# A change to a kernel

A Trainium2 kernel in raw Bass. Each change is traced through the code before it is run; then its result is given, and at the end why.

## The inputs

From the reference program:

~~~python
D_MODEL = 2048
BATCH = 1
SEQ = 256
DEPTH = 1
MEM_LEN = 256
MEM_HEADS = 4
MEM_HEAD_DIM = D_MODEL // MEM_HEADS
BLOCK_Q = 128
SB_HEADS = 8
SB_HEAD_DIM = D_MODEL // 16
SB_WIDTH = SB_HEADS * SB_HEAD_DIM
DIFF_HEADS = 8
DIFF_V_DIM = D_MODEL // 16
DIFF_QK_DIM = DIFF_V_DIM // 2
DIFF_Q_WIDTH = DIFF_HEADS * 2 * DIFF_QK_DIM
DIFF_WIDTH = DIFF_HEADS * DIFF_V_DIM
MIX_WIDTH = SB_WIDTH + DIFF_WIDTH
IN_SPLITS = (SB_WIDTH, SB_WIDTH, SB_WIDTH, DIFF_Q_WIDTH, DIFF_Q_WIDTH, DIFF_WIDTH)
IN_WIDTH = sum(IN_SPLITS)
ROPE_DIM = DIFF_QK_DIM // 4
ROPE_THETA = 500000.0
PEER_HEADS = 8
N_KEYS = 128
N_EXPERTS = N_KEYS * N_KEYS
PEER_TOPK = 16
PEER_QUERY_DIM = 256
PEER_HALF = PEER_QUERY_DIM // 2
PEER_TOKEN_BLOCK = 128
LN_EPS = 1e-5
RMS_EPS = 1e-6
DEEPNORM_ALPHA = (2 * DEPTH) ** 0.25
DEEPNORM_BETA = (8 * DEPTH) ** -0.25
kernel_name = "hybrid_stickbreak_diffattn_peer_deepnorm"
_drawn_inputs = setup_inputs
def setup_inputs(seed: int = 0) -> dict:
    key = jax.random.key(seed)
    ks = jax.random.split(key, 24)
    f32 = jnp.float32
    beta = DEEPNORM_BETA
    nrm = lambda k, shape: jax.random.normal(k, shape, dtype=f32)
    col_scale = jnp.concatenate([jnp.ones((2 * SB_WIDTH,), f32), beta * jnp.ones((SB_WIDTH,), f32),
                                 jnp.ones((2 * DIFF_Q_WIDTH,), f32), beta * jnp.ones((DIFF_WIDTH,), f32)])
    mkv_scale = jnp.concatenate([jnp.ones((D_MODEL,), f32), beta * jnp.ones((D_MODEL,), f32)])
    return {
        "x": nrm(ks[0], (BATCH, SEQ, D_MODEL)),
        "mem": nrm(ks[1], (BATCH, MEM_LEN, D_MODEL)),
        "w_in": nrm(ks[2], (DEPTH, D_MODEL, IN_WIDTH)) * (D_MODEL ** -0.5) * col_scale,
        "sb_norm_gain": 1.0 + 0.02 * nrm(ks[3], (DEPTH, SB_HEADS, SB_HEAD_DIM)),
        "df_lambda": 0.1 * nrm(ks[4], (DEPTH, 4, DIFF_QK_DIM)),
        "df_subln_gain": 1.0 + 0.02 * nrm(ks[5], (DEPTH, DIFF_V_DIM)),
        "w_o": nrm(ks[6], (DEPTH, MIX_WIDTH, D_MODEL)) * (MIX_WIDTH ** -0.5) * beta,
        "ln1_gain": 1.0 + 0.02 * nrm(ks[7], (DEPTH, D_MODEL)),
        "ln1_bias": 0.02 * nrm(ks[8], (DEPTH, D_MODEL)),
        "w_mq": nrm(ks[9], (DEPTH, D_MODEL, D_MODEL)) * (D_MODEL ** -0.5),
        "w_mkv": nrm(ks[10], (DEPTH, D_MODEL, 2 * D_MODEL)) * (D_MODEL ** -0.5) * mkv_scale,
        "w_mo": nrm(ks[11], (DEPTH, D_MODEL, D_MODEL)) * (D_MODEL ** -0.5) * beta,
        "ln2_gain": 1.0 + 0.02 * nrm(ks[12], (DEPTH, D_MODEL)),
        "ln2_bias": 0.02 * nrm(ks[13], (DEPTH, D_MODEL)),
        "w_pq": nrm(ks[14], (DEPTH, D_MODEL, PEER_HEADS * PEER_QUERY_DIM)) * (D_MODEL ** -0.5),
        "peer_sub_keys": nrm(ks[15], (DEPTH, 2, N_KEYS, PEER_HALF)) * (PEER_HALF ** -0.5),
        "peer_u": nrm(ks[16], (DEPTH, N_EXPERTS, D_MODEL)) * (D_MODEL ** -0.5),
        "peer_v": nrm(ks[17], (DEPTH, N_EXPERTS, D_MODEL)) * beta,
        "ln3_gain": 1.0 + 0.02 * nrm(ks[18], (DEPTH, D_MODEL)),
        "ln3_bias": 0.02 * nrm(ks[19], (DEPTH, D_MODEL)),
    }
def setup_inputs(seed=0):
    import zlib
    import numpy as np
    out = dict(_drawn_inputs(seed))
    spreads = {}
    factors = {'df_lambda': 3.234,
     'ln3_gain': 23.036,
     'ln3_bias': 23.541,
     'df_subln_gain': 2.676,
     'sb_norm_gain': 2.927}
    for name, (base, spread) in spreads.items():
        noise = np.random.default_rng([zlib.crc32(name.encode()), seed]).standard_normal(out[name].shape)
        drawn = base * np.exp(spread * noise) if base else spread * noise
        out[name] = __import__('jax').numpy.asarray(drawn.astype(out[name].dtype))
    for name, factor in factors.items():
        out[name] = (out[name] * factor).astype(out[name].dtype)
    return out
~~~

## The kernel

This version passes the check below. Parts that the changes do not touch are left out, as marked.

~~~python
import math
from collections import namedtuple
from contextlib import ExitStack
import concourse.bass as bass
from concourse import mybir
F32 = mybir.dt.float32
F32R = mybir.dt.float32r
U32 = mybir.dt.uint32
ALU = mybir.AluOpType
ACT = mybir.ActivationFunctionType
AX_X = mybir.AxisListType.X
P = 128
BANK = 512
# ... lines 14 to 19 left out
class Steps:
    def __init__(self, eng, sem):
        self.eng, self.sem, self.base, self.n = eng, sem, 0, 0
# ... lines 23 to 25 left out
    def wait(self, but=0):
        self.eng.wait_ge(self.sem, self.base + self.n - but)
    def enter(self, i, per):
        self.start, self.per = self.base + self.n, per
        self.base, self.n = self.start + i * per, 0
    def leave(self, times):
        assert self.n == self.per, (self.n, self.per)
        self.base, self.n = self.start + times * self.per, 0
def layer_program(nc, x, mem, w_in, sb_gain, df_lambda, df_gain, w_o, ln1_g, ln1_b, w_mq, w_mkv,
                  w_mo, ln2_g, ln2_b, w_pq, sub_keys, peer_u, peer_v, ln3_g, ln3_b, rope, out):
    D = x.shape[2]
    NT = x.shape[1] // P
    T = NT * P
    KB = D // P
    SK = 2
    NS = KB // SK
    NP = D // BANK
    SBH, DH = sb_gain.shape[1], sb_gain.shape[2]
    SBW = SBH * DH
    QD = df_lambda.shape[2]
    ROT = rope.shape[1] // 2
    PH = w_pq.shape[2] // (2 * P)
    NKEY = sub_keys.shape[2]
# ... lines 49 to 51 left out
    SB_SCALE, DF_SCALE, M_SCALE = DH ** -0.5, QD ** -0.5, (D // MH) ** -0.5
    assert (P, T, KB, NP) == (DH, 2 * P, 16, 4) and NKEY == P and PH == SBH == 8
    x_rows = x[0].rearrange("(t p) n -> p t n", p=P)
    mem_rows = mem[0].rearrange("(t p) n -> p t n", p=P)
# ... lines 56 to 62 stand in the diff
        def sb(name, cols, dt=F32):
            return ctx.enter_context(nc.sbuf_tensor(name, [P, cols], dt))
        def sem(name):
            return ctx.enter_context(nc.semaphore(name))
        RC = NT * D
        RAW, SPLIT = 8, 4
        SC = SK * BANK
        base = -(-nc.sbuf_base // 32) * 32
        TEMPS = 5632
# ... lines 72 to 76 left out
        HOME = {n: RING + s * RC for s, n in enumerate((2, 4, 6, 0, 1, 3, 5))}
        TA = RING + 7 * RC
        r0, r1, r2, r3, r4, r5, r6 = [at(f"region{n}", HOME[n], RC) for n in range(7)]
        p0, p1, p3, p4 = [at(f"parts{n}", HOME[n], RC, F32R) for n in (0, 1, 3, 4)]
        ring = at("weight_ring", 0, RING)
        ta = at("temps", TA, TEMPS)
# ... lines 83 to 87 left out
        before, neg_after, neg_ones = [masks[:, n * P:(n + 1) * P] for n in range(3)]
# ... lines 89 to 96 left out
        def mixed_rest(k):
            kind, b, hh = k // SBH, k % SBH // 2, k % 2
# ... lines 99 to 111 left out
        mem_in, mv, key_scores = rows(r6), rows(r6), rows(r6)
        def slots(r, n, first=0):
            return [r[:, (first + s) * SC:(first + s + 1) * SC] for s in range(n)]
        raw, w_hi, w_lo = slots(ring, RAW), slots(split_ring, SPLIT), slots(split_ring, SPLIT, SPLIT)
        UW = KB // 2 * P
        US = 3
# ... lines 118 to 138 stand in the diff
        u_hi = [at(f"u_hi{s}", HOME[5] + (2 * US + s) * UW, UW, F32R) for s in range(US)]
        xw = r0
# ... lines 141 to 147 stand in the diff
        e_hi, e_lo = [[ta_parts[:, 4096 + (2 * n + s) * T:4096 + (2 * n + s + 1) * T] for s in range(2)]
                      for n in range(2)]
        g_ring = [ta[:, 5120 + s * T:5120 + (s + 1) * T] for s in range(2)]
# ... lines 151 to 158 stand in the diff
            return [(slice((2 * q + n) * T, (2 * q + n + 1) * T), 2 * (q % 2) + n) for n in range(2)]
        ident = sb("ident", P)
        rope_cs = sb("rope_cs", NT * 2 * ROT)
        dfg = sb("dfg", DH)
        keysT = sb("keysT", 2 * NKEY)
        iota = sb("iota", TOPK)
        small = sb("small", 128)
        token = sb("token", NT * PH)
        idx_all = sbg[:, 0:NT * P].bitcast(U32)
# ... lines 168 to 174 stand in the diff
        k_st = ta[:, 0:512]
        df_st = ta[:, 512:1536].rearrange("p (t q c) -> p t q c", t=NT, q=2)
        ZC = 3 * P
        e_z = [ta[:, 1536 + n * ZC:1536 + (n + 1) * ZC] for n in range(2)]
        sp_z = [ta[:, 2304 + n * ZC:2304 + (n + 1) * ZC] for n in range(2)]
        sb_n = ta[:, 1536:2048].rearrange("p (b c) -> p b c", b=4)
# ... lines 181 to 191 left out
        def search_temps(r, c):
            def f(first, cols):
                return r[:, c + first:c + first + cols]
            ints = f(1216, 80).bitcast(U32)
            return Temps(sc=f(1296, 256), left=f(0, 256), cand=f(256, 256), cand_left=f(512, 256), hot=f(0, 512),
# ... lines 197 to 203 stand in the diff
        lam_s = small[:, 1:3]
        lam_e = small[:, 3:5]
# ... lines 206 to 219 left out
        pool_step, dve_step, act_step = sem("pool_step"), sem("dve_step"), sem("act_step")
# ... lines 221 to 234 left out
        z_landed, gb_landed = sem("z_landed"), sem("gb_landed")
# ... lines 236 to 241 left out
        spilled, x2_landed = sem("spilled"), sem("x2_landed")
# ... lines 243 to 245 left out
        u_landed = [sem(f"u_landed{s}") for s in range(US)]
        u_turned, u_hi_ready, u_lo_ready, u_used = sem("u_turned"), sem("u_hi_ready"), sem("u_lo_ready"), sem("u_used")
        gelu_ready = sem("gelu_ready")
        g_landed, e_scaled = [sem(f"g_landed{s}") for s in range(2)], sem("e_scaled")
# ... lines 250 to 258 stand in the diff
        PS = 2 * NS
        IN_PAIRS = w_in.shape[2] // (2 * BANK)
        MKV0 = IN_PAIRS
        WO0 = MKV0 + w_mkv.shape[2] // (2 * BANK)
# ... lines 263 to 271 left out
        def _(sp):
            def load_x(qs):
                for q in qs:
                    cols = slice(q * BANK, (q + 1) * BANK)
                    sp.dma_start(x_in[:, :, cols], x_rows[:, :, cols]).then_inc(x_landed[q], 16)
            def load_pair(w, i, pair, first=False):
                for j in range(PS):
                    if not (first and j < RAW):
                        sp.wait_ge(lo_ready, pair * PS + (j + 1 - RAW))
                    cols = w[0][:, bass.ds(i * 2 * BANK + (j // NS) * BANK, BANK)]
                    src = cols.rearrange("(s k p) n -> s p k n", s=NS, p=P)[j % NS]
                    dst = raw[j % RAW].rearrange("p (k n) -> p k n", k=SK)
                    sp.dma_start(dst, src).then_inc(w_landed[j % RAW], 16)
# ... lines 285 to 288 left out
            sp.dma_start(mem_in, mem_rows).then_inc(mem_landed, 16)
# ... lines 290 to 294 left out
            def load_query_weights(pair, js):
                rows_of = w_pq[0].rearrange("(m q k s) n -> m q s k n", m=2, q=4, k=KB // 2)
                for j in js:
                    sp.wait_ge(lo_ready, (PQ0 + pair) * PS + (j + 1 - RAW))
                    m, k = j % NS // 4, SK * (j % 4)
                    cols = slice((2 * pair + j // NS) * BANK, (2 * pair + j // NS + 1) * BANK)
                    for q in range(4):
                        dst = raw[j % RAW][32 * q:32 * q + 32, :].rearrange("p (k n) -> p k n", k=SK)
                        sp.dma_start(dst, rows_of[m][q][:, k:k + SK, cols]).then_inc(w_landed[j % RAW], 16)
            load_query_weights(0, range(12))
            sp.wait_ge(x_ready, 2 * NP)
            sp.dma_start(x2_dram, r5[:, :]).then_inc(spilled, 16)
            for c in range(8):
                dst = picked_dram.rearrange("t (c k s) -> t c k s", c=8, s=32)[:, c]
                sp.dma_start(dst, by_mixed(x2[P - PICKED:P, 1, :])[:, c // 4, :, c % 4]).then_inc(spilled, 16)
            load_query_weights(0, range(12, PS))
            load_query_weights(1, range(PS))
            def load_u(i, h, slot):
                src = peer_u[0][bass.ds(i * P, P), h * (D // 2):(h + 1) * (D // 2)]
                src = src.rearrange("(c r) (q x) -> q r c x", c=4, q=4)
                for q in range(4):
                    dst = u_raw[slot][32 * q:32 * q + 32, :].rearrange("p (c x) -> p c x", c=4)
                    sp.dma_start(dst, src[q]).then_inc(u_landed[slot], 16)
            sp.wait_ge(spilled, 16 * 9)
            sp.wait_ge(turned, 32)
            for u in range(US):
                load_u(u // 2, u % 2, u)
            for u in range(US, 8):
                sp.wait_ge(u_turned, u - US + 1)
                load_u(u // 2, u % 2, u % US)
            with sp.Fori(0, (UNITS - 8) // 6 - 0) as n:
                for k in range(6):
                    u = 8 + k
                    sp.wait_ge(u_turned, n * 6 + (u - US + 1))
                    load_u(n * 3 + u // 2, u % 2, u % US)
            for u in range(8 + (UNITS - 8) // 6 * 6, UNITS):
                sp.wait_ge(u_turned, u - US + 1)
                load_u(u // 2, u % 2, u % US)
            def load_gates(i, b):
                sp.dma_start(g_ring[b][:, 0:ET], gates_by_expert[bass.ds(i * P, P), 0:ET]).then_inc(g_landed[b], 16)
            def load_v(i, b, first=False):
# ... lines 336 to 351 stand in the diff
                    sp.wait_ge(e_scaled, i * 2 + (b - 1))
                    load_gates(i * 2 + b, b)
                    load_v(i * 2 + b, b)
            for n in range(2 * NT):
                t, cols = n // 2, slice(n % 2 * D // 2, (n % 2 + 1) * D // 2)
                sp.wait_ge(y_ready, n + 1)
                sp.dma_start(out_rows[:, t, cols], y_out[:, t, cols]).then_inc(y_stored, 16)
            sp.wait_ge(y_stored, 16 * 2 * NT)
        @block.tensor
        def _(pe):
# ... lines 362 to 369 left out
            def slices(kind, js, pair, acts, par, spare):
                b0 = 2 * par
                for j in js:
# ... lines 373 to 376 left out
                    for k in range(SK):
                        kk = j % NS * SK + k
                        a_hi, a_lo = acts[0][kk], acts[1][kk]
                        first, last = kk == 0, kk == KB - 1
# ... lines 381 to 560 left out
            def native_unit(i, h, slot, b):
                pe.wait_ge(u_turned, i * 2 + (h + 1))
                for k in range(KB // 2):
                    kk = h * (KB // 2) + k
# ... lines 565 to 572 stand in the diff
                    for n, (u, x) in enumerate(((u_hi[slot], x2T[0]), (u_hi[slot], x2T[1]), (u_lo[slot], x2T[0]))):
                        m = nc.tensor.matmul(ps[:, b, 0:ET], u[:, c], x[kk][:, 0:ET], start=kk == 0 and n == 0,
                                             stop=kk == KB - 1 and n == 2)
                m.then_inc(u_used, 1)
            def plain_block(i, b):
# ... lines 578 to 603 stand in the diff
                    m = nc.tensor.matmul(ps[:, 4 * t + q, :], e[:, c], v, start=first and n == 0, stop=False,
                                         skip_group_check=True)
                return m
            def last_block(i, b):
                pe.wait_ge(e_lo_ready, i + 1)
                for t in range(NT):
# ... lines 610 to 613 left out
                    m.then_inc(v_used, 2)
            def mix_block(i, b, first=False):
                for q in range(4):
                    if q == 0:
                        pe.wait_ge(e_lo_ready, i + 1)
                    if first and q == 0:
                        pe.wait_ge(pad_set, 1)
                    if first and q == 1:
                        pe.wait_ge(gelu_ready, NKEY + HELD)
# ... lines 623 to 625 left out
                    m.then_inc(v_used, 1)
            pe.wait_ge(gelu_ready, NKEY - 1 + HELD)
# ... lines 628 to 633 left out
            pe.wait_ge(fold_set, 5)
            pe.wait_ge(line_used, LINES)
# ... lines 636 to 640 left out
        def _(act):
# ... lines 642 to 644 left out
            act.dma_start(lam_in, df_lambda[0].rearrange("a d -> (a d)").partition_broadcast(P)).then_inc(small_landed, 16)
            act.dma_start(sbg[:, :], sb_gain[0].rearrange("h d -> (h d)").partition_broadcast(P)).then_inc(small_landed, 16)
            act.dma_start(dfg[:, :], df_gain[0].partition_broadcast(P)).then_inc(small_landed, 16)
# ... lines 648 to 702 left out
            def attention_body(b, kind):
# ... lines 704 to 728 left out
                dst, width = (r5, 2 * BANK) if kind == "cols" else (mv, BANK)
# ... lines 730 to 783 left out
            nc.scalar.activation(keysT[:, :], ps[:, 7, 0:2 * NKEY], ACT.Copy).then_inc(keysT_copied, 1)
            copy_turned_whole(p1, 24, [xw[:, g * 2 * T:(g + 1) * 2 * T] for g in range(8)])
            def copy_scores(n, tk, panels=NP):
                act.wait_ge(ks_copied, panels + CREDIT)
                nc.scalar.activation(tk.sc, r6[:, bass.ds(n * 2 * NKEY, 2 * NKEY)], ACT.Copy).then_inc(sc_ready, 1)
            def gate_exps(n, tk):
                act.wait_ge(top_ready, n + 1)
                nc.scalar.activation(tk.ntop, tk.top[:, 0:1], ACT.Copy, scale=-1.0).then_inc(ntop_ready, 1)
                act.wait_ge(ntop_ready, n + 1)
                nc.scalar.activation(tk.top, tk.top, ACT.Exp, bias=tk.ntop, accum_out=tk.gsum).then_inc(gexp_ready, 1)
            def gate_shares(n, tk):
                act.wait_ge(gexp_ready, n + 1)
                act.wait_ge(gsum_ready, n + 1)
                nc.scalar.activation(gate_all[:, bass.ds(n * TOPK, TOPK)], tk.top, ACT.Copy, scale=tk.gsum).then_inc(gate_ready, 1)
            for i in range(NP // 2):
# ... lines 799 to 808 left out
                if i == 0:
                    split_hi(PQ0, range(4, 11))
                    take_queries(0)
                    split_hi(PQ0, [11])
                    take_scores(0)
                    copy_scores(0, tk_first, 1)
                    split_hi(PQ0, range(12, 19))
                    take_queries(1)
                    split_hi(PQ0, [19])
                    take_scores(1)
                    gate_exps(0, tk_first)
                    copy_scores(1, tk_first, 1)
                    split_hi(PQ0, range(20, 23))
                    gate_shares(0, tk_first)
                    split_hi(PQ0, [23])
                else:
                    split_hi(PQ0 + i, range(8, 11))
                    take_queries(0)
                    split_hi(PQ0 + i, [11])
                    take_scores(0)
                    gate_exps(1, tk_first)
                    split_hi(PQ0 + i, range(12, 16))
                    gate_shares(1, tk_first)
                    take_queries(1)
                    take_scores(1)
            def take_hidden(i, b):
                act.wait_ge(u_used, i * 2 + 2)
                nc.scalar.activation(E[:, bass.ds(i * ET, ET)], ps[:, b, 0:ET], ACT.Gelu).then_inc(gelu_ready, 1)
            def unit_hi(u, slot):
                act.wait_ge(u_turned, u + 1)
                nc.scalar.activation(u_hi[slot][:, :], u_t[slot][:, :], ACT.Copy).then_inc(u_hi_ready, 1)
            act.preload_act_table_set("gelu_and_others")
            for m in range(DENSE):
                n = m + EARLY
                last = m == DENSE - 1
                copy_scores(n, tk_first)
                for b in range(3):
                    take_hidden(m * 3 + b, b)
                    if b == 1:
                        gate_exps(n, tk_first)
                        if last:
                            for u in range(NATIVE, NATIVE + 2):
                                unit_hi(u, u % US)
# ... lines 852 to 874 stand in the diff
                for b in range(3):
                    for h in range(2):
                        unit_hi(n * 6 + (done + 3 + 2 * b + h), (2 * b + h) % US)
                    take_hidden(n * 3 + (done // 2 + b), b)
            unit_hi(UNITS - 1, (UNITS - 1) % US)
            take_hidden(NKEY - 2, (NKEY - 2) % 3)
            def expert_parts(i, b, first=False):
                act.wait_ge(e_scaled, i + 1)
                if not first:
                    act.wait_ge(v_used, i * 4 - 4)
                nc.scalar.activation(e_hi[b][:, 0:ET], E[:, bass.ds(i * ET, ET)], ACT.Copy).then_inc(e_hi_ready, 1)
            def v_part(i, pair, b, q, first=False):
                if q % 2 == 0:
                    act.wait_ge(v_landed[2 * b + q // 2], pair * 16 + 16)
                if not first:
                    act.wait_ge(v_used, i * 4 + (q - 3))
# ... lines 891 to 898 left out
            act.wait_ge(u_turned, UNITS)
            v_part(0, 0, 0, 0, first=True)
            act.wait_ge(u_used, UNITS - 1)
            expert_parts(0, 0, True)
            v_part(0, 0, 0, 1, first=True)
            take_hidden(NKEY - 1, (NKEY - 1) % 3)
            expert_parts(1, 1, True)
            for q in range(2, 4):
                v_part(0, 0, 0, q, first=True)
            v_parts(0, 1)
# ... lines 909 to 915 stand in the diff
                    v_parts(pair, b)
            v_parts(NKEY // 2 - 1, 0)
            v_parts(NKEY // 2 - 1, 1, last=True)
        @block.gpsimd
        def _(pool):
# ... lines 921 to 948 left out
            def power(src, dst, nth):
                pool.wait_ge(ms_ready, nth)
                nc.gpsimd.tensor_tensor(dst, src, nhalf, ALU.pow).then_inc(rms_ready, 1)
# ... lines 952 to 956 left out
            def stage(b):
                nc.gpsimd.tensor_copy(k_st, r1[:, bass.ds(b * 2 * T + SBH * T, 2 * T)]).then_inc(k_staged, 1)
                src = df_qk.rearrange("p t (q c) -> p t q c", q=2)[:, :, :, bass.ds(b * 2 * P, 2 * P)]
# ... lines 960 to 974 left out
            for n, (g, b) in enumerate(((ln1_g, ln1_b), (ln2_g, ln2_b))):
                if n:
                    pool.wait_ge(x_ready, 4 * n)
                pool.dma_start(gain_b, g[0].partition_broadcast(P)).then_inc(gb_landed, 16)
                if n == 0:
                    pool.dma_start(bias_b, b[0].partition_broadcast(P)).then_inc(gb_landed, 16)
                else:
                    for c in range(8):
                        src = b[0].rearrange("(c k s) -> c k s", c=8, s=32)[c]
                        pool.dma_start(by_mixed(bias_b)[:, c // 4, :, c % 4], src.partition_broadcast(P)).then_inc(gb_landed, 16)
                pool.wait_ge(var_ready, n + 1)
                nc.gpsimd.tensor_tensor(rstd, veps, nhalf[:, 0:NT], ALU.pow).then_inc(rstd_ready, 1)
                for g in range(8):
# ... lines 988 to 990 left out
                    src = xw[:, g * 2 * T:(g + 1) * 2 * T] if n else whole[g % 4]
                    nc.gpsimd.tensor_tensor(lo, src, hi.bitcast(F32), ALU.subtract).then_inc(turned_lo_ready, 1)
# ... lines 993 to 998 left out
            pool.wait_ge(ks_ready, NP)
            pool.memset(fold, 0.0).then_inc(fold_set, 1)
# ... lines 1001 to 1007 stand in the diff
                pool.wait_ge(gate_ready, n + 1)
                if n:
                    pool.wait_ge(g_added, n * TOPK * 16)
                carry_wait()
                for j in range(n * TOPK, (n + 1) * TOPK):
# ... lines 1013 to 1046 stand in the diff
        @block.vector
        def _(dve):
            steps = Steps(dve, dve_step)
# ... lines 1050 to 1085 left out
            for t in range(NT):
                part = df_qk[:, t].rearrange("p (h c) -> p h c", c=QD)[:, :, 0:ROT]
# ... lines 1088 to 1188 left out
            def norm(z, dst, nth):
# ... lines 1190 to 1194 left out
                dve.wait_ge(gb_landed, (32, 32 + 16 + 128)[nth])
# ... lines 1196 to 1221 left out
            for h in range(MH):
# ... lines 1223 to 1225 left out
                nc.vector.tensor_scalar(nmx[:, 2 * h:2 * h + 2], mx[:, 2 * h:2 * h + 2], -M_SCALE, None,
                                        ALU.mult).then_inc(cmax_ready, 1)
# ... lines 1228 to 1240 left out
            def turn_unit(u, slot, nth, held=True):
                dve.wait_ge(u_landed[slot], nth * 64)
                if held:
# ... lines 1244 to 1251 stand in the diff
                both = [slice(s * NKEY, (s + 1) * NKEY) for s in range(2)]
                first = [slice(16 * s, 16 * s + 8) for s in range(2)]
                second = [slice(16 * s + 8, 16 * s + 16) for s in range(2)]
# ... lines 1255 to 1304 left out
                nc.vector.tensor_scalar(idx_all[:, bass.ds(n * TOPK, TOPK)], tk.idxf, float(T), token[:, bass.ds(n, 1)],
                                        ALU.mult, ALU.add).then_inc(idx_ready, 1)
            GROUPS = 13
            split_lo(PQ0, range(4, 13))
            for n in range(EARLY):
                def rest_between(k):
                    steps.wait()
                    if k % 2 == 1:
                        split_lo(PQ0, [13 + 8 * n + k // 2])
                dve.wait_ge(sc_ready, n + 1)
                search(n, tk_first, rest_between)
                split_lo(PQ0, [20 + 8 * n])
            split_lo(PQ0, range(13 + 8 * EARLY, 2 * PS))
            for u in range(US):
                turn_unit(u, u, 1, held=False)
            turned_at = (2, 4, 6, 9, 11, 13)
            for m in range(DENSE):
                def turn_between(k):
                    steps.wait()
                    if k in turned_at:
                        u = m * 6 + US + turned_at.index(k)
# ... lines 1326 to 1372 stand in the diff
                for q in range(4):
                    dve.wait_ge(v_hi_ready, i * 4 + (q + 1))
                    nc.vector.tensor_tensor(v_lo[q], v_raw[2 * b + q // 2][:, q % 2 * QTR:(q % 2 + 1) * QTR],
# ... lines 1376 to 1412 stand in the diff
                    dve.wait_ge(x2_landed, 256)
                chunk = [slice(q * BANK, (q + 1) * BANK) for q in range(NP)]
                for q in range(NP + 1):
                    if q < NP:
                        steps.did(nc.vector.scalar_tensor_tensor(out=y_out[:, t, chunk[q]], in0=x2_back[:, t, chunk[q]], scalar=ALPHA,
                                                                 in1=ps[:, 4 * t + q, :], op0=ALU.mult, op1=ALU.add))
# ... lines 1419 to 1423 left out
                nc.vector.tensor_scalar(veps[:, t:t + 1], mvar[:, t, 1:2], LN_EPS, None, ALU.add).then_inc(var_ready, 1)
                dve.wait_ge(gb_landed, 208)
# ... lines 1426 to 1430 left out
                for n, c in enumerate(halves_of):
                    steps.wait(but=1 - n)
                    nc.vector.scalar_tensor_tensor(out=y_out[:, t, c], in0=y_out[:, t, c], scalar=rstd[:, t:t + 1],
                                                   in1=bias3_b[:, c], op0=ALU.mult, op1=ALU.add).then_inc(y_ready, 1)
# ... lines 1435 to 1457 left out
~~~

## The check

Each version is built for the chip and then run in the instruction-level simulator with its race detector on. The run must end, and the outputs must be finite and agree with the reference within bounds. A version can fail by a data race, a semaphore race, a deadlock, NaN or inf, wrong values, a read of memory that it has not written, or a refusal by the build. The simulator fills memory that was never written with NaN and refuses most reads of bytes that still belong to an earlier tile.

## Change 1, to the kernel above

~~~diff
--- before.py
+++ after.py
@@ -56,7 +56,7 @@
     out_rows = out[0].rearrange("(t p) n -> p t n", p=P)
     gates_dram = nc.dram_tensor("gates_scratch", (P * P * T,), F32, kind="Internal").ap()
     x2_dram = nc.dram_tensor("x2_scratch", (P, NT * D), F32, kind="Internal").ap()
-    picked_dram = nc.dram_tensor("x2_picked_scratch", (32, D), F32, kind="Internal").ap()
+    picked_dram = nc.dram_tensor("x2_picked_scratch", (16, D), F32, kind="Internal").ap()
     gates_by_one = gates_dram.rearrange("(e one) -> e one", one=1)
     gates_by_expert = gates_dram.rearrange("(e t) -> e t", t=T)
     with ExitStack() as ctx:
@@ -118,21 +118,18 @@
         UNITS = 2 * NKEY
         SEARCHES = NT * PH
         EARLY, DENSE = 2, 2
-        SPREAD, MOVED = SEARCHES - EARLY - DENSE, 3
+        SPREAD = SEARCHES - EARLY - DENSE
         NATIVE = 6 * DENSE
         PER = 18
-        PLAIN = (3, 7)
-        PICKED = 32
+        PICKED = 16
+        GROUPED = P // PICKED
         ET = T - PICKED
         LINES = 2 * P * PICKED // P
-        dot_after = {6 + 2 * c: c for c in range(LINES // 2)}
-        ACTED = 72
-        add_after = {ACTED + 2 + c * 8 // 5: c for c in range(LINES // 2)}
-        def split_rank(y):
-            body, y = y // PER, y % PER
-            return body * (PER - 2 * len(PLAIN)) + y - 2 * sum(2 * b + 1 < y for b in PLAIN)
-        def is_split(y):
-            return y % PER // 2 not in PLAIN
+        LINE_FROM, SUM_FROM = 4, 54
+        ACTED = SUM_FROM - 6
+        def line_items(first, i):
+            n = (i - first) // 2 * 3 + (i - first) % 2 * 1
+            return [m for m in ((n,) if (i - first) % 2 == 0 else (n, n + 1)) if 0 <= m < LINES // 2 * 4]
         u_raw = [at(f"u_raw{s}", HOME[5] + s * UW, UW) for s in range(US)]
         u_t = [at(f"u_turned{s}", HOME[5] + (US + s) * UW, UW) for s in range(US)]
         u_lo = [at(f"u_lo{s}", HOME[5] + (US + s) * UW, UW, F32R) for s in range(US)]
@@ -141,7 +138,7 @@
         E = at("experts", 0, NKEY * ET)
         HALF, QTR = D // 2, D // 4
         r5_parts = at("parts5", HOME[5], RC, F32R)
-        v_raw = [r5[:, s * HALF:(s + 1) * HALF] for s in range(2)] + [r3[:, s * HALF:(s + 1) * HALF] for s in range(2)]
+        v_raw = [r5[:, s * HALF:(s + 1) * HALF] for s in range(2)] + [r0[:, D + s * HALF:D + (s + 1) * HALF] for s in range(2)]
         v_hi, v_lo = [[parts_at] + [r5_parts[:, 2 * HALF + n * QTR:2 * HALF + (n + 1) * QTR]] +
                       [p3[:, (4 + 2 * s + n) * QTR:(5 + 2 * s + n) * QTR] for s in range(2)]
                       for n, parts_at in enumerate((mask_parts[:, 0:QTR], sbg_parts[:, SBW - QTR:SBW]))]
@@ -151,8 +148,8 @@
         x2_back, y_out = rows(at("x2_back", 0, RC)), rows(at("y_out", RC, RC))
         ends = at("last_gain_bias", 2 * RC, 2 * D)
         gain3_b, bias3_b = ends[:, 0:D], ends[:, D:2 * D]
-        lines = [r0[:, s * D:(s + 1) * D] for s in range(2)] + [ta[:, s * D:(s + 1) * D] for s in range(2)]
-        x2_four, line_sum = r1[:, 0:D], r1[:, D:2 * D]
+        lines = [r3[:, 0:D], ta[:, 0:D], ta[:, D:2 * D]]
+        x2_lines, line_sum = r1[:, 0:D], r1[:, D:2 * D]
         def by_mixed(a):
             return a.rearrange("p (h k q s) -> p h k q s", h=2, q=4, s=32)
         def mixed_parts(q):
@@ -168,7 +165,8 @@
         gate_all = sbg[:, NT * P:2 * NT * P]
         fold, pick_of = keysT[:, 0:P], keysT[:, P:2 * P].bitcast(U32)
         line_of, line_gate = rope_cs[:, 0:PICKED].bitcast(U32), rope_cs[:, PICKED:2 * PICKED]
-        line_dot, line_act = dfg[:, 0:PICKED], dfg[:, PICKED:2 * PICKED]
+        line_quarter = dfg[:, 0:4 * PICKED]
+        line_dot, line_act = dfg[:, 4 * PICKED:5 * PICKED], dfg[:, 5 * PICKED:6 * PICKED]
         cos2 = rope_cs[:, :].rearrange("p (t c) -> p t c", t=NT)[:, :, 0:ROT]
         sin2 = rope_cs[:, :].rearrange("p (t c) -> p t c", t=NT)[:, :, ROT:2 * ROT]
         HR = ROT // 2
@@ -197,7 +195,7 @@
                          hot_v=f(512, 512), val=f(1024, 32), ixf=f(1056, 32), ijf=f(1088, 32), picked=f(1120, 32),
                          top=f(1152, 16), idxf=f(1168, 16), gsum=f(1184, 1), ntop=f(1185, 1), ix=ints[:, 0:32],
                          pos=ints[:, 32:48], ij=ints[:, 48:80])
-        tk_first, tk_last = search_temps(r4, 0), search_temps(r6, 4 * T)
+        tk_first, tk_last = search_temps(r4, 0), search_temps(r0, 0)
         lam_in = ta[:, 0:4 * QD]
         lam_pr = ta[:, 4 * QD:5 * QD]
         neg_lam = small[:, 0:1]
@@ -250,9 +248,9 @@
         v_landed = [sem(f"v_landed{s}") for s in range(4)]
         e_hi_ready, e_lo_ready, v_hi_ready, v_lo_ready = sem("e_hi_ready"), sem("e_lo_ready"), sem("v_hi_ready"), sem("v_lo_ready")
         v_used = sem("v_used")
-        pick_ready, pick_landed, x2_four_landed = sem("pick_ready"), sem("pick_landed"), sem("x2_four_landed")
+        pick_ready, pick_landed, x2_lines_landed = sem("pick_ready"), sem("pick_landed"), sem("x2_lines_landed")
         fold_set, pad_set = sem("fold_set"), sem("pad_set")
-        line_landed = [sem(f"line_landed{s}") for s in range(4)]
+        line_landed = [sem(f"line_landed{s}") for s in range(3)]
         line_used, line_acted, line_weighed = sem("line_used"), sem("line_acted"), sem("line_weighed")
         waited, waited_dve = sem("waited"), sem("waited_dve")
         y_ready, y_stored = sem("y_ready"), sem("y_stored")
@@ -336,16 +334,14 @@
                 for n in range(2):
                     if first and b == 0:
                         sp.wait_ge(u_turned, UNITS - n)
-                    elif first:
-                        sp.wait_ge(u_used, UNITS)
-                    else:
+                    elif not first:
                         sp.wait_ge(v_lo_ready, i * 4 + (2 * n + 2 - 8))
                     sp.dma_start(v_raw[2 * b + n], peer_v[0][bass.ds(i * NKEY, NKEY), n * HALF:(n + 1) * HALF])\
                         .then_inc(v_landed[2 * b + n], 16)
             sp.wait_ge(g_added, NT * PH * TOPK * 16)
             for b in range(2):
                 load_gates(b, b)
-            for b in range(2):
+            for b in (1, 0):
                 load_v(b, b, first=True)
             with sp.Fori(1, NKEY // 2) as i:
                 for b in range(2):
@@ -565,8 +561,8 @@
                     m = nc.tensor.matmul(ps[:, b, 0:ET], u_t[slot][:, k * P:(k + 1) * P], xw[:, kk * T:kk * T + ET],
                                          start=kk == 0, stop=kk == KB - 1)
                 m.then_inc(u_used, 1)
-            def split_unit(rank, h, slot, b):
-                pe.wait_ge(u_lo_ready, rank + (h + 1))
+            def split_unit(i, h, slot, b):
+                pe.wait_ge(u_lo_ready, i * 2 + (h + 1 - NATIVE))
                 for k in range(KB // 2):
                     kk = h * (KB // 2) + k
                     c = slice(k * P, (k + 1) * P)
@@ -578,26 +574,22 @@
                 pe.wait_ge(gelu_ready, i + 1)
                 for h in range(2):
                     native_unit(i, h, (2 * b + h) % US, b)
-            def split_block(i, b, rank):
+            def split_block(i, b):
                 pe.wait_ge(gelu_ready, i + 1)
                 for h in range(2):
-                    split_unit(rank, h, (2 * b + h) % US, b)
+                    split_unit(i, h, (2 * b + h) % US, b)
             with pe.Fori(0, DENSE) as m:
                 for b in range(3):
                     plain_block(m * 3 + b, b)
             with pe.Fori(0, SPREAD) as m:
                 for b in range(PER // 2):
-                    i = m * (PER // 2) + (NATIVE // 2 + b)
-                    if b in PLAIN:
-                        plain_block(i, b % 3)
-                    else:
-                        split_block(i, b % 3, m * split_rank(PER) + split_rank(2 * b))
+                    split_block(m * (PER // 2) + (NATIVE // 2 + b), b % 3)
             done = NATIVE // 2 + SPREAD * PER // 2
             with pe.Fori(0, (NKEY - done) // 3) as m:
                 for b in range(3):
-                    split_block(m * 3 + (done + b), b, m * 6 + (split_rank(SPREAD * PER) + 2 * b))
+                    split_block(m * 3 + (done + b), b)
             for i in range(NKEY - (NKEY - done) % 3, NKEY):
-                split_block(i, i % 3, split_rank(SPREAD * PER) + 2 * (i - done))
+                split_block(i, i % 3)
             def products(t, q, b, first=False):
                 c = slice(t * P, (t + 1) * P)
                 for n, (e, v) in enumerate(((e_hi[b], v_hi[q]), (e_hi[b], v_lo[q]), (e_lo[b], v_hi[q]))):
@@ -852,23 +844,16 @@
                 if last:
                     unit_hi(NATIVE + 2, (NATIVE + 2) % US)
                 gate_shares(n, tk_first)
-            def spread_search(m, tk):
-                n = m + (EARLY + DENSE)
-                copy_scores(n, tk)
+            act.preload_act_table_set("gelu_and_others")
+            with act.Fori(0, SPREAD) as m:
+                copy_scores(m + (EARLY + DENSE), tk_last)
                 for b in range(PER // 2):
                     for h in range(2):
-                        y = 3 + 2 * b + h
-                        if is_split(y):
-                            unit_hi(m * PER + (NATIVE + y), (2 * b + h) % US)
+                        unit_hi(m * PER + (NATIVE + 3 + 2 * b + h), (2 * b + h) % US)
                     take_hidden(m * (PER // 2) + (NATIVE // 2 + b), b % 3)
                     if b == 5:
-                        gate_exps(n, tk)
-                gate_shares(n, tk)
-            act.preload_act_table_set("gelu_and_others")
-            with act.Fori(0, SPREAD - MOVED) as m:
-                spread_search(m, tk_first)
-            with act.Fori(SPREAD - MOVED, SPREAD) as m:
-                spread_search(m, tk_last)
+                        gate_exps(m + (EARLY + DENSE), tk_last)
+                gate_shares(m + (EARLY + DENSE), tk_last)
             act.preload_act_table_set("gelu_and_others")
             done = NATIVE + SPREAD * PER
             with act.Fori(0, (UNITS - 4 - done) // 6) as n:
@@ -909,7 +894,7 @@
             with act.Fori(1, ACTED // 2) as pair:
                 for b in range(2):
                     v_parts(pair, b)
-            act.wait_ge(line_used, LINES // 2)
+            act.wait_ge(line_used, LINES // 2 + 1)
             nc.scalar.activation(line_act, line_dot, ACT.Gelu).then_inc(line_acted, 1)
             with act.Fori(ACTED // 2, NKEY // 2 - 1) as pair:
                 for b in range(2):
@@ -1001,7 +986,8 @@
             pool.wait_ge(fold_set, 1)
             for j in range(4):
                 d = slice(32 * j, 32 * j + 32)
-                nc.gpsimd.tensor_copy(fold[d, P - 32:P], ident[d, d]).then_inc(fold_set, 1)
+                nc.gpsimd.tensor_tensor(fold[d, P - 16:P], ident[d, 32 * j:32 * j + 16], ident[d, 32 * j + 16:32 * j + 32],
+                                        ALU.add).then_inc(fold_set, 1)
             pool.wait_ge(fold_set, 5)
             for n in range(NT * PH):
                 pool.wait_ge(idx_ready, n + 1)
@@ -1013,34 +999,34 @@
                     pool.indirect_dma_start(gates_by_one, bass.IndirectOffsetOnAxis(ap=idx_all[:, j:j + 1], axis=0),
                                             gate_all[:, j:j + 1], None, compute_op=ALU.add).then_inc(g_added, 16)
             pool.wait_ge(pick_ready, 1)
-            for j in range(4):
-                to, of = slice(32 * j, 32 * j + 32), slice(P - PICKED, P)
-                pool.dma_start(line_of[to], pick_of[of, 32 * j:32 * j + 32]).then_inc(pick_landed, 16)
-                pool.dma_start(line_gate[to], gate_all[of, P + 32 * j:P + 32 * j + 32]).then_inc(pick_landed, 16)
+            for j in range(GROUPED):
+                to, of = slice(PICKED * j, PICKED * j + PICKED), slice(P - PICKED, P)
+                pool.dma_start(line_of[to], pick_of[of, 16 * j:16 * j + 16]).then_inc(pick_landed, 16)
+                pool.dma_start(line_gate[to], gate_all[of, P + 16 * j:P + 16 * j + 16]).then_inc(pick_landed, 16)
             pool.wait_ge(u_used, UNITS - 1)
             for e in e_hi + e_lo:
                 m = pool.memset(e[:, ET:T].bitcast(F32), 0.0)
             m.then_inc(pad_set, 1)
-            pool.wait_ge(u_used, UNITS)
-            for j in range(4):
-                pool.dma_start(x2_four[32 * j:32 * j + 32, :], picked_dram).then_inc(x2_four_landed, 16)
-            pool.wait_ge(pick_landed, 128)
+            pool.wait_ge(v_used, 4)
+            for j in range(GROUPED):
+                pool.dma_start(x2_lines[PICKED * j:PICKED * j + PICKED, :], picked_dram).then_inc(x2_lines_landed, 16)
+            pool.wait_ge(pick_landed, 2 * GROUPED * 16)
             for c in range(LINES):
-                if c >= 4:
-                    pool.wait_ge(line_used, c - 3)
+                if c >= 3:
+                    pool.wait_ge(line_used, c - 2 + int(c - 3 >= LINES // 2))
                 carry_wait()
                 k = c % PICKED
-                pool.indirect_dma_start(lines[c % 4], None, (peer_u if c < PICKED else peer_v)[0],
-                                        bass.IndirectOffsetOnAxis(ap=line_of[:, k:k + 1], axis=0)).then_inc(line_landed[c % 4], 16)
-                if c == LINES // 2 + 12:
-                    pool.wait_ge(e_lo_ready, 64)
-                    pool.dma_start(gain3_b, ln3_g[0].partition_broadcast(P)).then_inc(gb_landed, 16)
-                    pool.dma_start(bias3_b, ln3_b[0].partition_broadcast(P)).then_inc(gb_landed, 16)
-                if LINES // 2 + 12 <= c < LINES // 2 + 28:
-                    t, q = divmod(c - LINES // 2 - 12, 8)
-                    src = by_mixed(x2_dram[:, t * D:(t + 1) * D])[:, q // 4, :, q % 4]
-                    dst = x2_back[:, t, q * T:(q + 1) * T].rearrange("p (k s) -> p k s", s=32)
-                    pool.dma_start(dst, src).then_inc(x2_landed, 16)
+                pool.indirect_dma_start(lines[c % 3], None, (peer_u if c < PICKED else peer_v)[0],
+                                        bass.IndirectOffsetOnAxis(ap=line_of[:, k:k + 1], axis=0)).then_inc(line_landed[c % 3], 16)
+            pool.wait_ge(e_lo_ready, NKEY - 32)
+            pool.dma_start(gain3_b, ln3_g[0].partition_broadcast(P)).then_inc(gb_landed, 16)
+            pool.dma_start(bias3_b, ln3_b[0].partition_broadcast(P)).then_inc(gb_landed, 16)
+            for n in range(16):
+                t, q = divmod(n, 8)
+                pool.wait_ge(e_lo_ready, NKEY - 31 + n)
+                src = by_mixed(x2_dram[:, t * D:(t + 1) * D])[:, q // 4, :, q % 4]
+                dst = x2_back[:, t, q * T:(q + 1) * T].rearrange("p (k s) -> p k s", s=32)
+                pool.dma_start(dst, src).then_inc(x2_landed, 16)
             for t in range(NT):
                 pool.wait_ge(var_ready, 3 + t)
                 nc.gpsimd.tensor_tensor(rstd[:, t:t + 1], veps[:, t:t + 1], nhalf[:, 0:1], ALU.pow).then_inc(rstd_ready, 1)
@@ -1244,8 +1230,8 @@
                     dve.wait_ge(u_used, u - (US - 1))
                 nc.vector.transpose(u_t[slot][:, :].rearrange("p (k c r) -> p c k r", k=KB // 2, c=4),
                                     u_raw[slot][:, :].rearrange("p (c k s) -> p c k s", c=4, k=KB // 2)).then_inc(u_turned, 1)
-            def unit_lo(rank, slot):
-                dve.wait_ge(u_hi_ready, rank + 1)
+            def unit_lo(u, slot):
+                dve.wait_ge(u_hi_ready, u - (NATIVE - 1))
                 nc.vector.tensor_tensor(u_lo[slot][:, :], u_t[slot][:, :], u_hi[slot][:, :].bitcast(F32),
                                         ALU.subtract).then_inc(u_lo_ready, 1)
             def search(n, tk, gap):
@@ -1326,47 +1312,41 @@
                         turn_unit(u, u % US, u // US + 1)
                     elif m == DENSE - 1 and k in (12, 14):
                         u = NATIVE + (k - 12) // 2
-                        unit_lo(u - NATIVE, u % US)
+                        unit_lo(u, u % US)
                 dve.wait_ge(sc_ready, m + (EARLY + 1))
                 search(m + EARLY, tk_first, turn_between)
             def turn_and_lo(k, m, order=lambda: None):
                 u = NATIVE + US + k
-                split = is_split(k + 2)
-                if not split:
-                    order()
                 turn_unit(m * PER + u, u % US, m * (PER // US) + (u // US + 1))
-                if split:
-                    order()
-                    unit_lo(m * split_rank(PER) + split_rank(k + 2), (u - 1) % US)
+                order()
+                unit_lo(m * PER + (u - 1), (u - 1) % US)
             def spread_search(m, tk):
                 for k in range(PER - 15):
                     turn_and_lo(k, m)
                 turn_and_lo(PER - 15, m, lambda: dve.wait_ge(sc_ready, m + (EARLY + DENSE + 1)))
                 search(m + (EARLY + DENSE), tk, lambda k: turn_and_lo(PER - 15 + k, m, steps.wait))
-            for first, end, tk in ((0, SPREAD - MOVED, tk_first), (SPREAD - MOVED, SPREAD, tk_last)):
-                with dve.Fori(first, end) as m:
-                    steps.enter(m - first if first else m, GROUPS)
-                    spread_search(m, tk)
-                steps.leave(end - first)
+            with dve.Fori(0, SPREAD) as m:
+                steps.enter(m, GROUPS)
+                spread_search(m, tk_last)
+            steps.leave(SPREAD)
             dve.wait_ge(idx_ready, SEARCHES)
-            nc.vector.tensor_scalar(pick_of[P - PICKED:P, :], idx_all[P - PICKED:P, P:2 * P], 8, None,
+            nc.vector.tensor_scalar(pick_of[P - 32:P, :], idx_all[P - 32:P, P:2 * P], 8, None,
                                     ALU.logical_shift_right).then_inc(pick_ready, 1)
             done = NATIVE + SPREAD * PER
-            ranked = split_rank(SPREAD * PER)
             with dve.Fori(0, (UNITS - 4 - done) // 6) as n:
                 for k in range(6):
                     u = done + US + k
                     turn_unit(n * 6 + u, u % US, n * 2 + (u // US + 1))
-                    unit_lo(n * 6 + (ranked + US + k - 1), (u - 1) % US)
+                    unit_lo(n * 6 + (u - 1), (u - 1) % US)
             u = UNITS - 1
             turn_unit(u, u % US, u // US + 1)
-            unit_lo(ranked + u - 1 - done, (u - 1) % US)
-            unit_lo(ranked + u - done, u % US)
+            unit_lo(u - 1, (u - 1) % US)
+            unit_lo(u, u % US)
             def scale(i, b):
                 dve.wait_ge(g_landed[b], i // 2 * 16 + 16 if isinstance(i, int) else i * 8 + (16 - 8 * b))
                 now = E[:, bass.ds(i * ET, ET)]
                 nc.vector.tensor_tensor(now, now, g_ring[b][:, 0:ET], ALU.mult).then_inc(e_scaled, 1)
-            def rests(i, b, last=False):
+            def rests(i, b, between=lambda q: None, last=False):
                 dve.wait_ge(e_hi_ready, i + 1)
                 nc.vector.tensor_tensor(e_lo[b][:, 0:ET], E[:, bass.ds(i * ET, ET)], e_hi[b][:, 0:ET].bitcast(F32), ALU.subtract)\
                     .then_inc(e_lo_ready, 1)
@@ -1376,37 +1356,54 @@
                                             v_hi[q].bitcast(F32), ALU.subtract).then_inc(v_lo_ready, 1)
                     if q == 0 and not last:
                         scale(i + 1, 1 - b)
+                    between(q)
             dve.wait_ge(gelu_ready, 1 + HELD)
             scale(0, 0)
             dve.wait_ge(gelu_ready, NKEY - 1 + HELD)
-            def line_here(c):
-                dve.wait_ge(line_landed[c % 4], c // 4 * 16 + 16)
-            def dot_line(c):
+            def dot_quarter(n):
+                c, q = divmod(n, 4)
+                if n == 0:
+                    dve.wait_ge(x2_lines_landed, GROUPED * 16)
+                if q == 0:
+                    dve.wait_ge(line_landed[c % 3], c // 3 * 16 + 16)
+                part = slice(q * BANK, (q + 1) * BANK)
+                m = nc.vector.tensor_tensor_reduce(lines[c % 3][:, part], lines[c % 3][:, part], x2_lines[:, part],
+                                                   1.0, 0.0, ALU.mult, ALU.add, line_quarter[:, n:n + 1])
+                if q == 3:
+                    m.then_inc(line_used, 1)
+            def add_quarter(n):
+                c, q = divmod(n, 4)
+                slot = (LINES // 2 + c) % 3
+                if q == 0:
+                    dve.wait_ge(line_landed[slot], (LINES // 2 + c) // 3 * 16 + 16)
+                    if c == 0:
+                        dve.wait_ge(line_weighed, 1)
+                    else:
+                        dve.wait_ge(line_used, LINES // 2 + 1 + c)
+                part = slice(q * BANK, (q + 1) * BANK)
                 if c == 0:
-                    dve.wait_ge(x2_four_landed, 64)
-                line_here(c)
-                nc.vector.tensor_tensor_reduce(lines[c % 4], lines[c % 4], x2_four, 1.0, 0.0, ALU.mult, ALU.add,
-                                               line_dot[:, c:c + 1]).then_inc(line_used, 1)
-            def add_line(c):
-                line_here(LINES // 2 + c)
-                if c == 0:
-                    dve.wait_ge(line_weighed, 1)
-                    m = nc.vector.tensor_scalar(line_sum, lines[c % 4], line_dot[:, c:c + 1], None, ALU.mult)
+                    m = nc.vector.tensor_scalar(line_sum[:, part], lines[slot][:, part], line_dot[:, 0:1], None, ALU.mult)
                 else:
-                    dve.wait_ge(line_used, LINES // 2 + c)
-                    m = nc.vector.scalar_tensor_tensor(out=line_sum, in0=lines[c % 4], scalar=line_dot[:, c:c + 1],
-                                                       in1=line_sum, op0=ALU.mult, op1=ALU.add)
-                m.then_inc(line_used, 1)
+                    m = nc.vector.scalar_tensor_tensor(out=line_sum[:, part], in0=lines[slot][:, part],
+                                                       scalar=line_dot[:, c:c + 1], in1=line_sum[:, part],
+                                                       op0=ALU.mult, op1=ALU.add)
+                if q == 3:
+                    m.then_inc(line_used, 1)
             for i in range(NKEY):
-                rests(i, i % 2, last=i == NKEY - 1)
-                if i in dot_after:
-                    dot_line(dot_after[i])
-                if i == ACTED + 1:
+                def line_work(q):
+                    for first, work in ((LINE_FROM, dot_quarter), (SUM_FROM, add_quarter)):
+                        for k, n in enumerate(line_items(first, i) if i >= first else ()):
+                            if q == 1 + 2 * k:
+                                work(n)
+                rests(i, i % 2, line_work, last=i == NKEY - 1)
+                if i == ACTED - 2:
+                    dve.wait_ge(line_used, LINES // 2)
+                    nc.vector.tensor_reduce(line_dot, line_quarter.rearrange("p (c q) -> p c q", q=4), AX_X,
+                                            ALU.add).then_inc(line_used, 1)
+                if i == ACTED + 2:
                     dve.wait_ge(line_acted, 1)
-                    dve.wait_ge(pick_landed, 128)
+                    dve.wait_ge(pick_landed, 2 * GROUPED * 16)
                     nc.vector.tensor_tensor(line_dot, line_act, line_gate, ALU.mult).then_inc(line_weighed, 1)
-                if i in add_after:
-                    add_line(add_after[i])
             for t in range(NT):
                 dve.wait_ge(v_used, NKEY * 4 - 2 + 2 * t)
                 if t == 0:
~~~

### Trace

1. Inventory, in diff order.
   - `picked_dram` goes to 16 rows. PICKED is 16, GROUPED 8, ET 240, LINES 32. `split_rank`, PLAIN and MOVED go. LINE_FROM is 4, SUM_FROM 54, ACTED 48.
   - `v_raw[2:4]` moves from r3 to r0[:, D:2D]. `lines` becomes three slots: r3[:, 0:D] and two in ta.
   - `line_quarter`, `line_dot` and `line_act` are laid out in dfg. `tk_last` moves to r0 column 0.
   - `x2_lines_landed` replaces the old semaphore, and `line_landed` has 3 entries.
   - SP drops the u_used wait before slot-1 v loads and swaps their order.
   - PE: every SPREAD block is split. ACT and DVE each run one SPREAD loop with `tk_last`. ACT waits line_used 17.
   - Pool: `fold` is built by an add, picks go in 8 groups, x2 lines wait v_used 4, three-slot gathers, and the tail loads come later.
   - DVE: the pick shift starts at partition 96; line work is in quarters inside `rests`; a `tensor_reduce` increments line_used.

2. E growth. E is 128*240 = 30720 columns, 28672 before. The definition of RING is left out. With 8 raw and 8 split slots of 1024 columns it would be 16384, so HOME[0] = 28672, which matches the old end of E. Then E ends at r0 column 2048 and `v_raw[2:4]` is r0 2048 to 4096, directly after it. Does E cross live bytes? Column 28672 is inside block 119 (28560 to 28800). xw is read only by `native_unit`, now called only for blocks 0 to 5. `take_hidden(5)` waits u_used 12, so all xw reads are over on ACT's path.

3. `tk_last` in r0 0 to 1552. First writer: `copy_scores(4, tk_last)`, after ACT's `take_hidden(5)`. DVE's search waits sc_ready 5, which follows that. The last search is n = 15 in trip m = 11. ACT's block 119 waits u_used 240, which needs u_lo_ready increments that DVE issues after the search loop; `gate_shares(15)` is earlier on ACT. Both ends close.

4. Key scores in r6. Score n sits at 24576 + 256n. When trip m starts, E holds 1440 + 2160m columns: for m = 11 that is 25200, against score 15 at 28416. For m = 0 it is 1440 against 25600. No score is overwritten before its copy.

5. Unit counts. Unit 12 needs u_hi_ready 12-11 = 1; PE block 6 h = 0 needs u_lo_ready 12+1-12 = 1. ACT's hi units are 12 to 14, then 15 + 18m to 32 + 18m (ending at 230), then 231 to 254, then 255. DVE's lo units are 12, 13, then 14 + 18m to 31 + 18m (ending at 229), then 230 to 253, then 254, 255. PE covers blocks 6 to 113, 114 to 125, 126, 127. The slots (2b+h)%3 match u%3: unit 254 gives 2.

6. Can ACT's `gate_exps` at b = 5 block DVE? ACT has then converted relative units up to 14. DVE gap g runs `turn_and_lo(3+g)`, whose lo is relative unit 5+g, so gap 10 wants relative unit 15, converted only after `gate_exps`. Before the change unit 15 was plain, and gap 11 (unit 16) was the first such need. top_ready must therefore be issued before gap 10. The body of `search` is left out. `turned_at` and (12, 14) show about 14 gaps, and after top come position, decode, conversion, one-hot, product, reduction and index. That suggests top is ready near gap 7 to 9. The printed lines show no cycle; some risk remains.

7. `load_v(1, first=True)` has no wait of its own. SP has just waited g_added for all 256 scatters. Pool issued the last 16 of them after gate_ready 16, which ACT reached after u_used 12. Old xw reads of r0[:, D:2D] are therefore ordered, and `tk_last` does not touch those columns. Slot 0 keeps its u_turned waits.

8. Pool start of lines. `pool.wait_ge(v_used, 4)` protects r1 and r3 (taken to hold the x2T parts; that definition is left out), plus u_t slots 1, 2 and u_hi slots 0, 1 under ta. mix_block 0 at q = 1 waits gelu_ready NKEY + HELD, so every hidden block was taken and u_used was 256. PE's q = 0 waits pad_set, which Pool signals before this wait, so no cycle. x2_lines_landed gets 8*16 = 128, as DVE asks; pick_landed gets 16*16 = 256, as asked.

9. Line slots. Gather c waits line_used c-2, plus one if c-3 >= 16. Dot c leaves c+1, the reduction leaves 17, add c leaves 18+c. c = 3 waits 1; c = 18 waits 16 (dot 15); c = 19 waits 18 (add 0); c = 31 waits 30 (add 12, line 28). Landing for add 0: slot 16%3 = 1, value 5*16+16 = 96, and slot 1 received lines 1, 4, 7, 10, 13, 16 = 96.

10. Schedule. `line_items(4, i)` gives i=4: 0; i=5: 1, 2; i=6: 3; i=46: 63. The reduction follows at i = 46 and waits line_used 16. All 64 columns of `line_quarter` are written. ACT, after blocks up to 47, waits 17; DVE's work at 46 needs only ACT block 46. DVE's line_acted wait is after block 50, whose parts ACT issues after the gelu. Adds run i = 54 to 96; add c waits 17+c, the count after add c-1. dfg use ends at column 96 of 128.

11. A moved total. line_used now ends at 33, but PE still has `pe.wait_ge(line_used, LINES)`, 32. Can PE read `line_sum` before add 15? Value 32 comes after add 14. The mix loop at that place is left out, but PE's `mix_block` calls wait e_lo_ready i+1 and the fold stands after them. Add 15 is at DVE trip 96, and every e_lo_ready above 97 comes from a later DVE instruction. The Trainium skill's PSUM page calls VectorE's queue strict FIFO; the quarters use the same property, signalling only at q = 3. With PE past block 126 the sum is complete, so the low count is covered.

12. Values. `fold` row 32j+r gets its one at column 112 + r%16, matching partitions 16j+s for token 112+s. The DMAs take `pick_of` and `gate_all` rows 112 to 127, 16 columns per head, for 8 heads. The shift covers partitions 96 to 127, a quadrant start, and its bytes are written before pick_ready. Column k of `line_of` is one expert per partition. `picked_dram` has 16 rows and x2 supplies 16.

13. Tail loads. gain3/bias3 occupy columns 8192 to 12288, E blocks 34 to 51, after e_lo_ready 96. x2_back covers blocks up to 17. gb_landed still ends at 208 and x2_landed at 256. The Pool waits 97 to 112 all come.

14. Operands. The `tensor_reduce` reads fp32 SBUF viewed as 16 by 4 and writes 16; the Pool add is SBUF only. The argument order (out, in, axis, op) cannot be compared with a printed call.

15. Weighing. No certain fault stands. The riskiest new access is PE's `line_sum` read under a count one short, closed by the `e_lo_ready` wait in `mix_block`. The unseen place of top_ready and the reduce call leave doubt. The forecast is that the version passes.

Verdict before the run: it passes the check (chance of passing: 77 in 100).

### Result

The version passed the check. It also gave the right result on a Trainium2 chip.

## Why change 1 passed

A near version failed with a data race:

~~~text
RaceCondition: Single-core race (core 0)
WRITE(temps_61) without proper synchronization with prior op WRITE(u_hi0_77) which is Activation instruction #543, but this WRITE is only synchronized with Activation instructions through #538.
Prior Instruction I-8334 : ACT Activation wait:S[u_turned]>=13 out=[dt.float32r@u_hi0_77_set:[[1024, 128], [1, 1024]]] in=[dt.float32@u_turned0_71_set:[[1024, 128], [1, 1024]], 0, 1, 0] func=ActivationFunctionType.Copy  update:S[u_hi_ready]++1
[cut]
~~~

From that version to this one (the hunks that bear on the fault; 7 others are left out):

~~~diff
--- before.py
+++ after.py
@@ -196,5 +196,5 @@
                          top=f(1152, 16), idxf=f(1168, 16), gsum=f(1184, 1), ntop=f(1185, 1), ix=ints[:, 0:32],
                          pos=ints[:, 32:48], ij=ints[:, 48:80])
-        tk = search_temps(ta, 2048)
+        tk_first, tk_last = search_temps(r4, 0), search_temps(r0, 0)
         lam_in = ta[:, 0:4 * QD]
         lam_pr = ta[:, 4 * QD:5 * QD]
@@ -834,9 +834,9 @@
                 n = m + EARLY
                 last = m == DENSE - 1
-                copy_scores(n, tk)
+                copy_scores(n, tk_first)
                 for b in range(3):
                     take_hidden(m * 3 + b, b)
                     if b == 1:
-                        gate_exps(n, tk)
+                        gate_exps(n, tk_first)
                         if last:
                             for u in range(NATIVE, NATIVE + 2):
@@ -844,8 +844,8 @@
                 if last:
                     unit_hi(NATIVE + 2, (NATIVE + 2) % US)
-                gate_shares(n, tk)
+                gate_shares(n, tk_first)
             act.preload_act_table_set("gelu_and_others")
             with act.Fori(0, SPREAD) as m:
-                copy_scores(m + (EARLY + DENSE), tk)
+                copy_scores(m + (EARLY + DENSE), tk_last)
                 for b in range(PER // 2):
                     for h in range(2):
@@ -1315,5 +1315,5 @@
                         unit_lo(u, u % US)
                 dve.wait_ge(sc_ready, m + (EARLY + 1))
-                search(m + EARLY, tk, turn_between)
+                search(m + EARLY, tk_first, turn_between)
             def turn_and_lo(k, m, order=lambda: None):
                 u = NATIVE + US + k
~~~

The easiest place to break is the home of the search temporaries, since `unit_hi` runs in the middle of a search. `HOME[5] + 4096` is TA and UW is 1024, so `u_hi[0]` is ta 2048 to 3072 and `u_hi[1]` ta 3072 to 4096.

The near version had `tk = search_temps(ta, 2048)`, 1552 columns, ta 2048 to 3600, over both slots. The second DENSE trip issues `unit_hi(12, 0)` after `gate_exps`, while VectorE is still in `search(m + EARLY, ...)`. The message prints that conversion (`u_turned`>=13, `u_hi0`) against a write to `temps`, synchronized only through #538. The writer is likely a later temporary of that search; it is not named. The deciding rule is the message's: overlapping writes of two engines need an ordering wait.

Here `tk_first, tk_last = search_temps(r4, 0), search_temps(r0, 0)` keeps both off ta. r0 was `xw`, whose last readers are the `native_unit` calls; Pool's `lo` subtraction of the second norm reads it too, in the code before them. All spread blocks are now split, and `take_hidden(5)` waits `u_used` 12 before `copy_scores(4, tk_last)`. At the other end E reaches column 28672 only in block 119, whose `u_used` 240 needs `u_lo_ready` increments issued after the search loop. The starting kernel avoided the race with temporaries in r4, then in r6 from column 4 * T.

The trace in hindsight. The forecast was right. Step 3 decided it: r0 0 to 1552 is free from `take_hidden(5)` until block 119. Step 8 placed `u_hi` slots 0 and 1 under ta, the overlap that sank the near version, but did not link it to the temporaries. `tk_first` in r4 was not tested at its far end; E reaches it (column 20480) at block 85, long after search 3. One statement in step 2 is false: `xw` is not read only by `native_unit`, since Pool also takes `src = xw[...]` when it forms the low parts after the second norm. That read stands before the hidden blocks, and the race detector found no fault there, so the conclusion holds. Steps 2, 3 and 4 rested on a RING of 16384, whose line is left out; step 6 guessed where `top_ready` falls in `search`; step 8 assumed what r1 and r3 hold; step 14 left the reduce call open. The pass settles that the top value comes before the gap that needs unit 15, and that the reduce call builds and gives right values.

To carry over. When scratch for a search interleaved with other work is moved, compute its column range and compare it with every ring aliased there, including slots another engine first writes in mid-search; check both the last reader of the old contents and the first writer of the next.
